# A change to a kernel

A Trainium2 kernel in Tile for eight cores. Each change is traced through the code before it is run; then its result is given, and at the end why.

## The inputs

From the reference program:

~~~python
D_MODEL = 1024
BATCH = 1
SEQ = 2048
DEPTH = 1
CHUNK = 64
GMLP_BLOCK = 128
SB_QBLOCK = 128
MIX_WIDTH = D_MODEL
WIDTH_A = MIX_WIDTH // 2
WIDTH_B = MIX_WIDTH - WIDTH_A
HEAD_DIM = 64
HEADS_A = WIDTH_A // HEAD_DIM
HEADS_B = WIDTH_B // HEAD_DIM
IN_WIDTH = 3 * WIDTH_A + 4 * WIDTH_B
DEEPNORM_ALPHA = (2 * DEPTH) ** 0.25
DEEPNORM_BETA = (8 * DEPTH) ** -0.25
LN_EPS = 1e-5
kernel_name = "hybrid_gmlp_stickbreaking_deepnorm_adaln"
_first_inputs = setup_float32
_narrow_inputs = setup_float32
_drawn_inputs = setup_float32
def setup_float32(seed: int = 0) -> dict:
    key = jax.random.key(0)
    ks = jax.random.split(key, 12)
    f32 = jnp.float32
    x = jax.random.normal(ks[0], (BATCH, SEQ, D_MODEL), f32)
    c = jax.random.normal(ks[1], (BATCH, D_MODEL), f32)
    w_ada = jax.random.normal(ks[2], (DEPTH, D_MODEL, 3 * D_MODEL), f32) * (0.1 * D_MODEL ** -0.5)
    b_ada = jax.random.normal(ks[3], (DEPTH, 3 * D_MODEL), f32) * 0.02
    w_in = jax.random.normal(ks[4], (DEPTH, D_MODEL, IN_WIDTH), f32) * D_MODEL ** -0.5
    ln_v_g = 1.0 + 0.02 * jax.random.normal(ks[5], (DEPTH, WIDTH_A), f32)
    ln_v_b = 0.02 * jax.random.normal(ks[6], (DEPTH, WIDTH_A), f32)
    w_spatial = jax.random.normal(ks[7], (DEPTH, HEADS_A, GMLP_BLOCK, GMLP_BLOCK), f32) * GMLP_BLOCK ** -0.5
    b_spatial = 1.0 + 0.02 * jax.random.normal(ks[8], (DEPTH, HEADS_A, GMLP_BLOCK), f32)
    w_out = jax.random.normal(ks[9], (DEPTH, MIX_WIDTH, D_MODEL), f32) * (MIX_WIDTH ** -0.5 * DEEPNORM_BETA)
    ln_g = 1.0 + 0.02 * jax.random.normal(ks[10], (DEPTH, D_MODEL), f32)
    ln_b = 0.02 * jax.random.normal(ks[11], (DEPTH, D_MODEL), f32)
    return {"x": x, "c": c, "w_ada": w_ada, "b_ada": b_ada, "w_in": w_in,
            "ln_v_g": ln_v_g, "ln_v_b": ln_v_b, "w_spatial": w_spatial, "b_spatial": b_spatial,
            "w_out": w_out, "ln_g": ln_g, "ln_b": ln_b}
def setup_float32(seed=0):
    import zlib
    import numpy as np
    out = dict(_first_inputs(seed))
    spreads = {}
    factors = {'b_ada': 4.771,
     'ln_v_g': 8.0,
     'ln_v_b': 8.0,
     'b_spatial': 8.0,
     'ln_g': 2.923,
     'ln_b': 2.83}
    for name, (base, spread) in spreads.items():
        noise = np.random.default_rng([zlib.crc32(name.encode()), seed]).standard_normal(out[name].shape)
        drawn = base * np.exp(spread * noise) if base else spread * noise
        out[name] = __import__('jax').numpy.asarray(drawn.astype(out[name].dtype))
    for name, factor in factors.items():
        out[name] = (out[name] * factor).astype(out[name].dtype)
    return out
def setup_float32(seed=0):
    out = dict(_narrow_inputs(seed))
    wider = {'ln_v_g': 6.09, 'ln_v_b': 5.61, 'b_spatial': 5.46, 'ln_g': 3.28, 'ln_b': 3.29}
    for name, times in wider.items():
        mean = out[name].mean()
        out[name] = (mean + times * (out[name] - mean)).astype(out[name].dtype)
    return out
def setup_float32(seed=0):
    import zlib
    import numpy as np
    out = dict(_drawn_inputs(seed))
    spreads = {}
    factors = {}
    for name, (base, spread) in spreads.items():
        noise = np.random.default_rng([zlib.crc32(name.encode()), seed]).standard_normal(out[name].shape)
        drawn = base * np.exp(spread * noise) if base else spread * noise
        out[name] = __import__('jax').numpy.asarray(drawn.astype(out[name].dtype))
    for name, factor in factors.items():
        out[name] = (out[name] * factor).astype(out[name].dtype)
    return out
def setup_inputs():
    return {k: jnp.asarray(v).astype(jnp.bfloat16) for k, v in setup_float32(0).items()}
~~~

## The kernel

This version passes the check below.

~~~python
import concourse.bass as bass
import concourse.tile as tile
from concourse import mybir
BF = mybir.dt.bfloat16
F32 = mybir.dt.float32
I32 = mybir.dt.int32
AF = mybir.ActivationFunctionType
OP = mybir.AluOpType
AX = mybir.AxisListType
ET = mybir.EngineType
GROUPS = [list(range(8))]
ALPHA = 2.0 ** 0.25
ALPHA_HI = 1.1875
EPS = 1e-5
def input_shard_spec():
    ax = ("core_a", "core_b", "hbm")
    return {
        "w_ada": (None, None, ax),
        "b_ada": (None, ax),
        "ln_v_g": (None, ax),
        "ln_v_b": (None, ax),
        "w_spatial": (None, ax, None, None),
        "b_spatial": (None, ax, None),
    }
def rsqrt(nc, pool, var, n, tag):
    ve = pool.tile([128, n], F32, name=f"ve_{tag}")
    nc.vector.tensor_scalar(ve[:], var, 0.0, EPS, OP.max, OP.add)
    sh = pool.tile([128, n], I32, name=f"sh_{tag}")
    nc.vector.tensor_scalar(sh[:], ve[:].bitcast(I32), 1, None, OP.arith_shift_right)
    y = pool.tile([128, n], F32, name=f"y_{tag}")
    nc.vector.tensor_scalar(y[:].bitcast(I32), sh[:], -1.0, float(0x5F3759DF), OP.mult, OP.add)
    t = pool.tile([128, n], F32, name=f"t_{tag}")
    for _ in range(2):
        nc.vector.tensor_tensor(t[:], y[:], y[:], OP.mult)
        nc.vector.tensor_tensor(t[:], t[:], ve[:], OP.mult)
        nc.vector.tensor_scalar(t[:], t[:], -0.5, 1.5, OP.mult, OP.add)
        nc.vector.tensor_tensor(y[:], y[:], t[:], OP.mult)
    return y
def kernel(tc: tile.TileContext, ins: dict, outs: list) -> None:
    nc = tc.nc
    with (
        tc.sbuf_pool(name="const", bufs=1) as cp,
        tc.sbuf_pool(name="work", bufs=3) as wp,
        tc.psum_pool(name="ps", bufs=1) as pp,
        tc.manual_schedule(engines={ET.PE, ET.Activation, ET.DVE}),
    ):
        body(tc, nc, ins, outs, cp, wp, pp)
def body(tc, nc, ins, outs, cp, wp, pp):
    out = outs[0]
    mm = nc.tensor.matmul
    dve = nc.vector
    act = nc.scalar
    pid = nc.partition_id()
    x = ins["x"][0]
    w_in = ins["w_in"][0]
    w_out = ins["w_out"][0]
    early = tc.sbuf_pool(name="early", bufs=1)
    ep = early.__enter__()
    crow = cp.tile([8, 128], BF, name="crow")
    bada = cp.tile([3, 128], BF, name="bada")
    wada = ep.tile([128, 8, 384], BF, name="wada")
    nc.sync.dma_start(out=crow[:], in_=ins["c"][0].rearrange("(k p) -> k p", p=128))
    nc.sync.dma_start(out=bada[:], in_=ins["b_ada"][0].rearrange("(j p) -> j p", p=128))
    nc.sync.dma_start(out=wada[:], in_=ins["w_ada"][0].rearrange("(k p) n -> p k n", p=128))
    wt = ep.tile([128, 8, 448], BF, name="wt")
    w_in_v = w_in.rearrange("(k p) n -> p k n", p=128)
    def load_w(i, sec):
        return nc.sync.dma_start(out=wt[:, :, i * 64 : (i + 1) * 64], in_=w_in_v[:, :, bass.ds(pid * 64 + sec * 512, 64)])
    xs = ep.tile([128, 16, 1024], BF, name="xs")
    def load_x(t):
        return nc.sync.dma_start(out=xs[:, t : t + 2, :], in_=x[t * 128 : (t + 2) * 128, :].rearrange("(t p) d -> p t d", p=128))
    load_x(0)
    load_w(0, 3)
    load_w(1, 4)
    load_x(2)
    ident = cp.tile([128, 128], BF, name="ident")
    nc.gpsimd.memset(ident[:], 0.0)
    nc.gpsimd.affine_select(out=ident[:], in_=ident[:], pattern=[[-1, 128]], compare_op=OP.not_equal,
                            fill=1.0, base=0, channel_multiplier=1)
    ones = cp.tile([128, 128], BF, name="ones")
    dve.memset(ones[:], 1.0)
    kT = cp.tile([128, 2048], BF, name="kT")
    qT = cp.tile([128, 2048], BF, name="qT")
    dve.memset(kT[64:128, :], 0.0)
    dve.memset(qT[64:128, :], 0.0)
    vpad = cp.tile([128, 16, 128], BF, name="vpad")
    dve.memset(vpad[:, :, 0:64], 0.0)
    ptc = pp.tile([128, 8], BF, name="ptc", tag="misc", bufs=1)
    nc.tensor.transpose(ptc[:], crow[:], ident[:8, :8])
    cT = cp.tile([128, 8], BF, name="cT")
    dve.tensor_copy(cT[:], ptc[:])
    pm = pp.tile([128, 3], F32, name="pm", tag="misc", bufs=1)
    for j in range(3):
        mm(pm[:, j : j + 1], bada[:], ident[:3, j : j + 1], start=True, stop=False)
        for k in range(8):
            mm(pm[:, j : j + 1], wada[:, k, j * 128 : (j + 1) * 128], cT[:, k : k + 1], start=False, stop=(k == 7))
    modr = cp.tile([128, 3], F32, name="modr")
    gate_inst = dve.tensor_copy(modr[:], pm[:])
    modall = cp.tile([128, 8, 3], F32, name="modall")
    with tc.collective(replica_groups=GROUPS, shared_outs=[modall[:]], sems=1) as cc:
        inc = cc.remote_dma_broadcast_einops(modall[:], modr[:], remote_sem=cc.sems[0], repeat="R p f -> S p R f")
        cc.wait_inc(cc.sems[0], inc, acquire=[modall[:]])
    modf = modall[:].rearrange("p r f -> p (r f)")
    late_loads = [load_x(4), load_x(6), load_x(8), load_x(10), load_x(12), load_x(14)]
    late_loads += [load_w(4, 0), load_w(5, 1), load_w(6, 5), load_w(2, 2), load_w(3, 6)]
    for ld in late_loads:
        tc.add_manual_dep(ld.ins, gate_inst.ins.name, mybir.DependencyInfo(mybir.DependencyClass.Sync, mybir.DependencyReason.DATA), reason="queue order")
    lnvg = cp.tile([128, 64], BF, name="lnvg")
    lnvb = cp.tile([128, 64], BF, name="lnvb")
    wsp = cp.tile([128, 128], BF, name="wsp")
    bsp = cp.tile([128, 1], BF, name="bsp")
    nc.sync.dma_start(out=lnvg[:], in_=ins["ln_v_g"][0].partition_broadcast(128))
    nc.sync.dma_start(out=lnvb[:], in_=ins["ln_v_b"][0].partition_broadcast(128))
    nc.sync.dma_start(out=wsp[:], in_=ins["w_spatial"][0, 0])
    nc.sync.dma_start(out=bsp[:], in_=ins["b_spatial"][0, 0].rearrange("(p o) -> p o", o=1))
    wo = cp.tile([128, 8, 1024], BF, name="wo")
    nc.sync.dma_start(out=wo[0:64], in_=w_out[0:512, :].rearrange("(h p) n -> p h n", p=64))
    nc.sync.dma_start(out=wo[64:128], in_=w_out[512:1024, :].rearrange("(h p) n -> p h n", p=64))
    xr = cp.tile([128, 2, 1024], BF, name="xr")
    for c in range(4):
        nc.sync.dma_start(out=xr[(c % 2) * 64 : (c % 2) * 64 + 64, c // 2, :], in_=x[bass.ds(pid * 64 + c * 512, 64), :])
    lng = cp.tile([128, 512], BF, name="lng")
    lnb = cp.tile([128, 512], BF, name="lnb")
    for nh in range(2):
        for dst, nm in ((lng, "ln_g"), (lnb, "ln_b")):
            nc.sync.dma_start(out=dst[nh * 64 : nh * 64 + 64, :], in_=ins[nm][0, nh * 512 : (nh + 1) * 512].partition_broadcast(64))
    cs = cp.tile([128, 16, 128], BF, name="cs")
    nc.gpsimd.memset(cs[:, :, 0:64], 0.0)
    nc.gpsimd.memset(cs[:, :, 64:128], 1.0)
    for b in (64, 96):
        v = cs[:, :, b : b + 32]
        nc.gpsimd.affine_select(out=v, in_=v, pattern=[[1, 16], [-1, 32]], compare_op=OP.is_gt, fill=0.0, base=0, channel_multiplier=0)
    for b in (64, 96):
        v = kT[b : b + 16, :].rearrange("p (t f) -> p t f", f=128)
        nc.gpsimd.affine_select(out=v, in_=v, pattern=[[-1, 16], [0, 128]], compare_op=OP.not_equal,
                                fill=-1.0, base=0, channel_multiplier=1)
    tri = cp.tile([128, 128], BF, name="tri")
    nc.gpsimd.memset(tri[:], -1.0)
    nc.gpsimd.affine_select(out=tri[:], in_=tri[:], pattern=[[-1, 128]], compare_op=OP.is_ge,
                            fill=0.0, base=0, channel_multiplier=1)
    vcap = cp.tile([128, 128], BF, name="vcap")
    nc.gpsimd.memset(vcap[:], 3.0e38)
    nc.gpsimd.affine_select(out=vcap[:], in_=vcap[:], pattern=[[1, 128]], compare_op=OP.is_gt,
                            fill=0.0, base=0, channel_multiplier=-1)
    onesc = cp.tile([128, 128], BF, name="onesc")
    nc.gpsimd.memset(onesc[:], 1.0 / 128.0)
    ida = []
    for i, val in enumerate((ALPHA_HI, ALPHA - ALPHA_HI)):
        a = cp.tile([128, 128], BF, name=f"ida{i}")
        nc.gpsimd.tensor_scalar(a[:], ident[:], val, None, OP.mult)
        ida.append(a)
    pair = cp.tile([128, 128], F32, name="pair")
    nc.gpsimd.memset(pair[:], 0.0)
    for base in (0, 64, -64):
        nc.gpsimd.affine_select(out=pair[:], in_=pair[:], pattern=[[-1, 128]], compare_op=OP.not_equal,
                                fill=0.5, base=base, channel_multiplier=1)
    xT = cp.tile([128, 8, 2048], BF, name="xT")
    def tr(t):
        px = pp.tile([128, 8, 128], BF, name="px", tag="px", bufs=2)
        for k in range(8):
            nc.tensor.transpose(px[:, k, :], xs[:, t, k * 128 : (k + 1) * 128], ident[:])
        dst = xT[:, :, t * 128 : (t + 1) * 128]
        if t % 2 == 0:
            dve.tensor_copy(dst, px[:])
        else:
            act.copy(dst, px[:])
    for t in range(6):
        tr(t)
    shT = cp.tile([128, 8], BF, name="shT")
    sc1 = cp.tile([128, 8], F32, name="sc1")
    dve.tensor_scalar(sc1[:], modf[:, 8:16], 1.0, None, OP.add)
    dve.tensor_copy(shT[:], modf[:, 0:8])
    ws = cp.tile([128, 8, 448], BF, name="ws")
    def scale_w(lo, hi, eng):
        for k in range(8):
            eng.tensor_scalar(ws[:, k, lo:hi], wt[:, k, lo:hi], sc1[:, k : k + 1], None, OP.mult)
    scale_w(0, 128, dve)
    colb = cp.tile([128, 2], F32, name="colb")
    def col_bias(g, f):
        pb = pp.tile([128, 1], F32, name="pb", tag="misc", bufs=1)
        for k in range(8):
            mm(pb[:], wt[:, k, g * 128 : (g + 1) * 128], shT[:, k : k + 1], start=(k == 0), stop=(k == 7))
        dve.tensor_copy(colb[:, g : g + 1], pb[:])
    zs = cp.tile([128, 2048], BF, name="zs")
    ug = cp.tile([128, 16, 128], BF, name="ug")
    fill = []
    def add(cost, f):
        fill.append((cost, f))
    def unit_col(c, g):
        cols = slice(c * 512, (c + 1) * 512)
        p = [None]
        def step(k):
            def f():
                if k == 0:
                    p[0] = pp.tile([128, 512], F32, name="pcol", tag="pp", bufs=2)
                mm(p[0][:], ws[:, k, g * 128 : (g + 1) * 128], xT[:, k, cols], start=(k == 0), stop=(k == 7))
                if k == 7:
                    if g == 0:
                        dve.tensor_scalar(qT[0:64, cols], p[0][0:64, :], colb[0:64, 0:1], 0.125, OP.add, OP.mult)
                        dve.tensor_scalar(kT[0:64, cols], p[0][64:128, :], colb[64:128, 0:1], None, OP.add)
                    else:
                        dve.tensor_scalar(zs[:, cols], p[0][:], colb[:, 1:2], 0.5, OP.add, OP.mult)
            return f
        for k in range(8):
            add(512, step(k))
    rowb = cp.tile([128, 192], BF, name="rowb")
    def unit_row(t):
        p = [None]
        def step(j, k):
            def f():
                if j == 0 and k == 0:
                    p[0] = pp.tile([128, 2, 192], F32, name="prow", tag="pp", bufs=2)
                mm(p[0][:, j, :], xT[:, k, (t + j) * 128 : (t + j + 1) * 128], ws[:, k, 256:448], start=(k == 0), stop=False)
                if k == 7:
                    mm(p[0][:, j, :], onesc[:], rowb[:], start=False, stop=True)
                    if j == 1:
                        dve.tensor_copy(ug[:, t : t + 2, :], p[0][:, :, 0:128])
                        dve.tensor_copy(vpad[:, t : t + 2, 64:128], p[0][:, :, 128:192])
            return f
        for j in range(2):
            for k in range(8):
                add(192, step(j, k))
    def bias_rows():
        scale_w(256, 448, dve)
        shB = ep.tile([128, 8, 128], BF, name="shB")
        dve.tensor_copy(shB[:], shT[:].unsqueeze(2).to_broadcast([128, 8, 128]))
        pbr = pp.tile([128, 192], F32, name="pbr", tag="misc", bufs=1)
        for k in range(8):
            mm(pbr[:], shB[:, k, :], wt[:, k, 256:448], start=(k == 0), stop=(k == 7))
        dve.tensor_copy(rowb[:], pbr[:])
    def bias_z():
        scale_w(128, 256, dve)
        col_bias(1, None)
    lp = [None]
    L = {}
    def late_loads2():
        early.__exit__(None, None, None)
        late = tc.sbuf_pool(name="late", bufs=1, reuse_waits="tile")
        lp[0] = late.__enter__()
        L["pool"] = late
        dg = lp[0].tile([128, 8, 128], BF, name="dg")
        for j in range(8):
            nc.gpsimd.tensor_scalar(dg[:, j, :], ident[:], modf[:, 16 + j : 17 + j], None, OP.mult)
        gb = lp[0].tile([128, 1024], BF, name="gb")
        for n in range(2):
            pg = pp.tile([128, 512], F32, name="pg", tag="misc", bufs=1)
            mm(pg[:], ones[:], dg[:, n * 4 : n * 4 + 4, :], start=True, stop=True)
            dve.tensor_scalar(gb[:, n * 512 : (n + 1) * 512], pg[:], 1.0, None, OP.add)
        L["gb"] = gb
        L.update(wog=wo, xr=xr, lng=lng, lnb=lnb)
    def scale_wo(i):
        h, s = i // 2, slice((i % 2) * 512, (i % 2) * 512 + 512)
        dve.tensor_tensor(wo[:, h, s], wo[:, h, s], L["gb"][:, s], OP.mult)
    mixT = cp.tile([128, 2048], BF, name="mixT")
    def gmlp_a():
        l = lp[0]
        act.activation(ug[:, :, 64:128], ug[:, :, 64:128], AF.Gelu_apprx_tanh)
        act.activation(ug[:, :, 0:64], ug[:, :, 0:64], AF.Gelu_apprx_tanh)
        va = ug[:, :, 64:128]
        st = l.tile([128, 2, 16], F32, name="st")
        sqf = l.tile([128, 16, 64], F32, name="sqf")
        dve.tensor_reduce(st[:, 0, :], va, AX.X, OP.add)
        dve.tensor_tensor(sqf[:], va, va, OP.mult)
        dve.tensor_reduce(st[:, 1, :], sqf[:], AX.X, OP.add)
        stall = l.tile([128, 8, 32], F32, name="stall")
        with tc.collective(replica_groups=GROUPS, shared_outs=[stall[:]], sems=1) as cc:
            inc = cc.remote_dma_broadcast_einops(stall[:], st[:].rearrange("p a b -> p (a b)"), remote_sem=cc.sems[0],
                                                 repeat="R p f -> S p R f")
            cc.wait_inc(cc.sems[0], inc, acquire=[stall[:]])
        L["stall"] = stall
    def gmlp_b():
        l = lp[0]
        stall = L["stall"]
        va = ug[:, :, 64:128]
        tot = l.tile([128, 32], F32, name="tot")
        dve.tensor_reduce(tot[:], stall[:].rearrange("p r f -> p f r"), AX.X, OP.add)
        dve.tensor_scalar(tot[:], tot[:], 1.0 / 512.0, None, OP.mult)
        mu = tot[:, 0:16]
        var = l.tile([128, 16], F32, name="var")
        dve.tensor_tensor(var[:], mu, mu, OP.mult)
        dve.tensor_tensor(var[:], tot[:, 16:32], var[:], OP.subtract)
        rstd = rsqrt(nc, l, var[:], 16, "v")
        vh = l.tile([128, 16, 64], F32, name="vh")
        vhb = l.tile([128, 16, 64], BF, name="vhb")
        B3 = [128, 16, 64]
        dve.tensor_tensor(vh[:], va, mu.unsqueeze(2).to_broadcast(B3), OP.subtract)
        dve.tensor_tensor(vh[:], vh[:], rstd[:].unsqueeze(2).to_broadcast(B3), OP.mult)
        dve.tensor_tensor(vh[:], vh[:], lnvg[:].unsqueeze(1).to_broadcast(B3), OP.mult)
        dve.tensor_tensor(vhb[:], vh[:], lnvb[:].unsqueeze(1).to_broadcast(B3), OP.add)
        L["vhb"] = vhb
        nc.gpsimd.memset(wsp[0:64, 64:128], 0.0)
        bspf = l.tile([128, 1], F32, name="bspf")
        nc.gpsimd.tensor_copy(bspf[:], bsp[:])
        L["bspf"] = bspf
        L["wspT"] = l.tile([128, 128], BF, name="wspT")
        L["pgate"] = l.tile([128, 16, 64], BF, name="pgate")
    def gmlp_w():
        pw = pp.tile([128, 128], BF, name="pw", tag="misc", bufs=1)
        nc.tensor.transpose(pw[:], wsp[:], ident[:])
        dve.tensor_copy(L["wspT"][:], pw[:])
    def gmlp_mix(h):
        pg_ = L["pgate"]
        pmx = pp.tile([128, 8, 64], F32, name="pmx", tag="px", bufs=2)
        mm(pmx[:], L["wspT"][:], L["vhb"][:, h * 8 : (h + 1) * 8, :], start=True, stop=True)
        dve.scalar_tensor_tensor(pg_[:, h * 8 : (h + 1) * 8, :], pmx[:], L["bspf"][:], ug[:, h * 8 : (h + 1) * 8, 0:64],
                                 OP.add, OP.mult)
    def gmlp_t(h):
        pg_ = L["pgate"]
        pt = pp.tile([64, 8, 128], BF, name="pt", tag="px", bufs=2)
        for j in range(8):
            nc.tensor.transpose(pt[:, j, :], pg_[:, h * 8 + j, :], ident[:])
        cols = slice(h * 1024, (h + 1) * 1024)
        dve.tensor_tensor(mixT[0:64, cols], pt[:].rearrange("p a b -> p (a b)"), zs[0:64, cols], OP.mult)
    def silu(c):
        cols = slice(c * 512, (c + 1) * 512)
        th = wp.tile([128, 512], F32, name="th", bufs=2)
        act.activation(th[:], zs[:, cols], AF.Tanh)
        dve.scalar_tensor_tensor(zs[:, cols], th[:], 1.0, zs[:, cols], OP.add, OP.mult)
    col_bias(0, None)
    unit_col(0, 0)
    for _, f in fill:
        f()
    fill.clear()
    for c in range(1, 4):
        for t in range(4 * c, 4 * c + 4):
            if t >= 6:
                add(1024, lambda t=t: tr(t))
        unit_col(c, 0)
    add(1536, bias_rows)
    for t in range(0, 16, 2):
        unit_row(t)
    add(0, bias_z)
    add(0, late_loads2)
    add(0, gmlp_a)
    for c in range(4):
        unit_col(c, 1)
    total = sum(c for c, _ in fill)
    sps = {}
    pcs = {}
    def colsum(c, t, first, last):
        off = max(0, t - 4 * c) * 128
        if first:
            pcs[c] = pp.tile([128, 512], F32, name="pc", tag=("pc", "misc")[0], bufs=1)
        mm(pcs[c][:, off:], cs[:, t, :], sps[c, t][:], start=first, stop=last)
        if last:
            pc = pcs[c]
            cols = slice(c * 512, (c + 1) * 512)
            dve.tensor_copy(qT[64:96, cols], pc[64:96, :])
            hi = wp.tile([128, 512], BF, name="hi", bufs=2)
            dve.tensor_copy(hi[96:128, :], pc[96:128, :])
            dve.tensor_tensor(qT[96:128, cols], pc[96:128, :], hi[96:128, :], OP.subtract)
    def order(c):
        return [*range(4 * c, 4 * c + 4), *range(0, 4 * c)]
    blocks = [(c, t) for c in range(4) for t in order(c)]
    done = 0.0
    pend = []
    nwo = 0
    for i, (c, t) in enumerate(blocks):
        off = max(0, t - 4 * c) * 128
        pz = pp.tile([128, 512], F32, name="pzA", tag="pz", bufs=2)
        mm(pz[:, off:], kT[:, t * 128 : (t + 1) * 128], qT[:, c * 512 + off : (c + 1) * 512], start=True, stop=True)
        sp = cp.tile([128, 512 - off], BF, name=f"sp_{c}_{t}")
        sps[c, t] = sp
        act.activation(sp[:], pz[:, off:], AF.Softplus)
        if t >= 4 * c:
            nc.gpsimd.affine_select(out=sp[:, 0:128], in_=sp[:, 0:128], pattern=[[1, 128]], compare_op=OP.is_gt,
                                    fill=0.0, base=0, channel_multiplier=-1)
        pend.append((c, t, t == 4 * c, t == order(c)[-1]))
        goal = total * (i + 1) / len(blocks)
        while fill and done < goal:
            cost, f = fill.pop(0)
            f()
            done += cost
        if "gb" in L and nwo < 16:
            scale_wo(nwo)
            nwo += 1
        if len(pend) > 2:
            colsum(*pend.pop(0))
    for _, f in fill:
        f()
    for p in pend:
        colsum(*p)
    while nwo < 16:
        scale_wo(nwo)
        nwo += 1
    gmlp_b()
    gmlp_w()
    pzn = [0]
    pos = {}
    posn = [0]
    def av(c, t, w, off, first, last):
        if first:
            posn[0] += 1
            pos[c] = pp.tile([128, 512], F32, name="po", tag=("pc", "misc")[posn[0] % 2], bufs=1)
        mm(pos[c][:, off:], vpad[:, t, :], w[:, off:], start=first, stop=last)
        if last:
            cols = slice(c * 512, (c + 1) * 512)
            dve.tensor_tensor(mixT[64:128, cols], pos[c][64:128, :], zs[64:128, cols], OP.mult)
            a2a(c)
    recvs = {}
    def a2a(c):
        recv = lp[0].tile([128, 8, 64], BF, name=f"recv{c}")
        recvs[c] = recv
        src = mixT[:, c * 512 : (c + 1) * 512].rearrange("p (s f) -> p s f", f=64)
        with tc.collective(replica_groups=GROUPS, shared_outs=[recv[:]], sems=1) as cc:
            inc = cc.remote_dma_broadcast_einops(recv[:], src, remote_sem=cc.sems[0], rearrange="R p S f -> S p R f")
            cc.wait_inc(cc.sems[0], inc, acquire=[recv[:]])
    pys = {}
    def residual(c):
        py = pp.tile([128, 512], F32, name="py", tag="px", bufs=2)
        pys[c] = py
        for nh in range(2):
            for i in range(2):
                mm(py[nh * 64 : nh * 64 + 64, :], ida[i][:, (c % 2) * 64 : (c % 2) * 64 + 64], L["xr"][:, c // 2, nh * 512 : (nh + 1) * 512],
                   start=(i == 0), stop=False)
    def outproj(c):
        py = pys[c]
        l = lp[0]
        for h in range(8):
            for nh in range(2):
                mm(py[nh * 64 : nh * 64 + 64, :], recvs[c][:, h, :], L["wog"][:, h, nh * 512 : (nh + 1) * 512], start=False, stop=(h == 7))
        bst = l.tile([128, 6], F32, name=f"bst{c}")
        mv = l.tile([128, 2], F32, name=f"mv{c}")
        dve.bn_stats(bst[:], py[:])
        dve.bn_aggr(mv[:], bst[:])
        dve.scalar_tensor_tensor(mv[:, 1:2], mv[:, 0:1], mv[:, 0:1], mv[:, 1:2], OP.mult, OP.add)
        L["mv", c] = mv
    def norm(c):
        l = lp[0]
        py = pys[c]
        ps = pp.tile([128, 2], F32, name="pst", tag="px", bufs=2)
        mm(ps[:], pair[:], L["mv", c][:], start=True, stop=True)
        me = l.tile([128, 2], F32, name=f"me{c}")
        dve.tensor_copy(me[:], ps[:])
        t1 = l.tile([128, 512], F32, name="t1", bufs=2)
        dve.scalar_tensor_tensor(t1[:], py[:], me[:, 0:1], L["lng"][:], OP.subtract, OP.mult)
        var = l.tile([128, 1], F32, name=f"var{c}")
        dve.tensor_tensor(var[:], me[:, 0:1], me[:, 0:1], OP.mult)
        dve.tensor_tensor(var[:], me[:, 1:2], var[:], OP.subtract)
        rs = rsqrt(nc, l, var[:], 1, f"o{c}")
        y = l.tile([128, 512], BF, name="yo", bufs=2)
        dve.scalar_tensor_tensor(y[:], t1[:], rs[:], L["lnb"][:], OP.mult, OP.add)
        yall = l.tile([128, 8, 512], BF, name="yall", bufs=2)
        with tc.collective(replica_groups=GROUPS, shared_outs=[yall[:]], sems=1) as cc:
            inc = cc.remote_dma_broadcast_einops(yall[:], y[:], remote_sem=cc.sems[0], repeat="R p f -> S p R f")
            cc.wait_inc(cc.sems[0], inc, acquire=[yall[:]])
        for nh in range(2):
            nc.sync.dma_start(
                out=out[0, c * 512 : (c + 1) * 512, nh * 512 : (nh + 1) * 512].rearrange("(r p) n -> p r n", p=64),
                in_=yall[nh * 64 : nh * 64 + 64],
            )
    border = [2, 3, 0, 1]
    bl = [(c, t) for c in border for t in order(c)]
    events = {0: [lambda: silu(2)], 1: [lambda: silu(3)], 2: [lambda: silu(0)], 3: [lambda: silu(1)],
              4: [lambda: gmlp_mix(0)], 5: [lambda: gmlp_mix(1)], 7: [lambda: gmlp_t(1)], 8: [lambda: gmlp_t(0)],
              18: [lambda: residual(2)],
              22: [lambda: outproj(2)], 26: [lambda: norm(2)],
              35: [lambda: residual(3)], 37: [lambda: outproj(3)], 39: [lambda: norm(3)]}
    pend = []
    for i, (c, t) in enumerate(bl):
        off = max(0, t - 4 * c) * 128
        pzn[0] += 1
        pz = pp.tile([128, 512], F32, name="pzB", tag=("pz", "pp")[pzn[0] % 2], bufs=2)
        mm(pz[:, off:], kT[:, t * 128 : (t + 1) * 128], qT[:, c * 512 + off : (c + 1) * 512], start=True, stop=False)
        mm(pz[:, off:], tri[:], sps[c, t][:], start=False, stop=True)
        w = wp.tile([128, 512], BF, name="w", bufs=4)
        act.activation(w[:, off:], pz[:, off:], AF.Exp)
        if t >= 4 * c:
            dve.tensor_tensor(w[:, off : off + 128], w[:, off : off + 128], vcap[:], OP.min)
        pend.append((c, t, w, off, t == 4 * c, t == order(c)[-1]))
        if len(pend) > 3:
            av(*pend.pop(0))
        for e in events.get(i, ()):
            e()
    for p in pend:
        av(*p)
    for c in (0, 1):
        residual(c)
        outproj(c)
        norm(c)
    L["pool"].__exit__(None, None, None)
~~~

## The check

Each version is built for the chip and then run in the instruction-level simulator with its race detector on. The run must end, and the outputs must be finite and agree with the reference within bounds. A version can fail by a data race, a semaphore race, a deadlock, NaN or inf, wrong values, a read of memory that it has not written, or a refusal by the build. The simulator fills memory that was never written with NaN and refuses most reads of bytes that still belong to an earlier tile. Tile gives a tile its slot at its first write; tiles of one tag take their slots in the order in which the code first writes them, while other ready work may be reordered; a deadlock over slots is found when the kernel is built.

## Change 1, to the kernel above

~~~diff
--- before.py
+++ after.py
@@ -42,7 +42,7 @@
         tc.sbuf_pool(name="const", bufs=1) as cp,
         tc.sbuf_pool(name="work", bufs=3) as wp,
         tc.psum_pool(name="ps", bufs=1) as pp,
-        tc.manual_schedule(engines={ET.PE, ET.Activation, ET.DVE}),
+        tc.manual_schedule(engines={ET.PE, ET.Activation, ET.DVE, ET.SP}),
     ):
         body(tc, nc, ins, outs, cp, wp, pp)
 def body(tc, nc, ins, outs, cp, wp, pp):
@@ -184,6 +184,7 @@
     zs = cp.tile([128, 2048], BF, name="zs")
     ug = cp.tile([128, 16, 128], BF, name="ug")
     fill = []
+    L = {}
     def add(cost, f):
         fill.append((cost, f))
     def unit_col(c, g):
@@ -195,6 +196,7 @@
                     p[0] = pp.tile([128, 512], F32, name="pcol", tag="pp", bufs=2)
                 mm(p[0][:], ws[:, k, g * 128 : (g + 1) * 128], xT[:, k, cols], start=(k == 0), stop=(k == 7))
                 if k == 7:
+                    L["col", g, c] = True
                     if g == 0:
                         dve.tensor_scalar(qT[0:64, cols], p[0][0:64, :], colb[0:64, 0:1], 0.125, OP.add, OP.mult)
                         dve.tensor_scalar(kT[0:64, cols], p[0][64:128, :], colb[64:128, 0:1], None, OP.add)
@@ -232,21 +234,21 @@
         scale_w(128, 256, dve)
         col_bias(1, None)
     lp = [None]
-    L = {}
+    def gate_rows():
+        dg = ep.tile([128, 8, 128], BF, name="dg")
+        for j in range(8):
+            dve.tensor_scalar(dg[:, j, :], ident[:], modf[:, 16 + j : 17 + j], None, OP.mult)
+        gb = cp.tile([128, 1024], BF, name="gb")
+        for n in range(2):
+            pg = pp.tile([128, 512], F32, name="pg", tag="misc", bufs=1)
+            mm(pg[:], ones[:], dg[:, n * 4 : n * 4 + 4, :], start=True, stop=True)
+            dve.tensor_scalar(gb[:, n * 512 : (n + 1) * 512], pg[:], 1.0, None, OP.add)
+        L["gb"] = gb
     def late_loads2():
         early.__exit__(None, None, None)
         late = tc.sbuf_pool(name="late", bufs=1, reuse_waits="tile")
         lp[0] = late.__enter__()
         L["pool"] = late
-        dg = lp[0].tile([128, 8, 128], BF, name="dg")
-        for j in range(8):
-            nc.gpsimd.tensor_scalar(dg[:, j, :], ident[:], modf[:, 16 + j : 17 + j], None, OP.mult)
-        gb = lp[0].tile([128, 1024], BF, name="gb")
-        for n in range(2):
-            pg = pp.tile([128, 512], F32, name="pg", tag="misc", bufs=1)
-            mm(pg[:], ones[:], dg[:, n * 4 : n * 4 + 4, :], start=True, stop=True)
-            dve.tensor_scalar(gb[:, n * 512 : (n + 1) * 512], pg[:], 1.0, None, OP.add)
-        L["gb"] = gb
         L.update(wog=wo, xr=xr, lng=lng, lnb=lnb)
     def scale_wo(i):
         h, s = i // 2, slice((i % 2) * 512, (i % 2) * 512 + 512)
@@ -267,6 +269,12 @@
             inc = cc.remote_dma_broadcast_einops(stall[:], st[:].rearrange("p a b -> p (a b)"), remote_sem=cc.sems[0],
                                                  repeat="R p f -> S p R f")
             cc.wait_inc(cc.sems[0], inc, acquire=[stall[:]])
+        nc.gpsimd.memset(wsp[0:64, 64:128], 0.0)
+        bspf = l.tile([128, 1], F32, name="bspf")
+        nc.gpsimd.tensor_copy(bspf[:], bsp[:])
+        L["bspf"] = bspf
+        L["wspT"] = l.tile([128, 128], BF, name="wspT")
+        L["pgate"] = l.tile([128, 16, 64], BF, name="pgate")
         L["stall"] = stall
     def gmlp_b():
         l = lp[0]
@@ -288,12 +296,6 @@
         dve.tensor_tensor(vh[:], vh[:], lnvg[:].unsqueeze(1).to_broadcast(B3), OP.mult)
         dve.tensor_tensor(vhb[:], vh[:], lnvb[:].unsqueeze(1).to_broadcast(B3), OP.add)
         L["vhb"] = vhb
-        nc.gpsimd.memset(wsp[0:64, 64:128], 0.0)
-        bspf = l.tile([128, 1], F32, name="bspf")
-        nc.gpsimd.tensor_copy(bspf[:], bsp[:])
-        L["bspf"] = bspf
-        L["wspT"] = l.tile([128, 128], BF, name="wspT")
-        L["pgate"] = l.tile([128, 16, 64], BF, name="pgate")
     def gmlp_w():
         pw = pp.tile([128, 128], BF, name="pw", tag="misc", bufs=1)
         nc.tensor.transpose(pw[:], wsp[:], ident[:])
@@ -321,11 +323,17 @@
     for _, f in fill:
         f()
     fill.clear()
+    for t in range(6, 8):
+        add(1024, lambda t=t: tr(t))
     for c in range(1, 4):
-        for t in range(4 * c, 4 * c + 4):
-            if t >= 6:
-                add(1024, lambda t=t: tr(t))
         unit_col(c, 0)
+        if c < 3:
+            mms = fill[-8:]
+            del fill[-8:]
+            for j in range(4):
+                add(1024, lambda t=4 * c + 4 + j: tr(t))
+                fill.extend(mms[2 * j : 2 * j + 2])
+    add(1024, gate_rows)
     add(1536, bias_rows)
     for t in range(0, 16, 2):
         unit_row(t)
@@ -351,11 +359,15 @@
             dve.tensor_tensor(qT[96:128, cols], pc[96:128, :], hi[96:128, :], OP.subtract)
     def order(c):
         return [*range(4 * c, 4 * c + 4), *range(0, 4 * c)]
-    blocks = [(c, t) for c in range(4) for t in order(c)]
+    blocks = [(c, t) for c in (0, 1, 3, 2) for t in order(c)]
     done = 0.0
     pend = []
     nwo = 0
     for i, (c, t) in enumerate(blocks):
+        while ("col", 0, c) not in L:
+            cost, f = fill.pop(0)
+            f()
+            done += cost
         off = max(0, t - 4 * c) * 128
         pz = pp.tile([128, 512], F32, name="pzA", tag="pz", bufs=2)
         mm(pz[:, off:], kT[:, t * 128 : (t + 1) * 128], qT[:, c * 512 + off : (c + 1) * 512], start=True, stop=True)
@@ -363,18 +375,17 @@
         sps[c, t] = sp
         act.activation(sp[:], pz[:, off:], AF.Softplus)
         if t >= 4 * c:
-            nc.gpsimd.affine_select(out=sp[:, 0:128], in_=sp[:, 0:128], pattern=[[1, 128]], compare_op=OP.is_gt,
-                                    fill=0.0, base=0, channel_multiplier=-1)
+            dve.tensor_tensor(sp[:, 0:128], sp[:, 0:128], vcap[:], OP.min)
         pend.append((c, t, t == 4 * c, t == order(c)[-1]))
         goal = total * (i + 1) / len(blocks)
         while fill and done < goal:
             cost, f = fill.pop(0)
             f()
             done += cost
-        if "gb" in L and nwo < 16:
+        if i >= 20 and nwo < 16:
             scale_wo(nwo)
             nwo += 1
-        if len(pend) > 2:
+        if len(pend) > 3:
             colsum(*pend.pop(0))
     for _, f in fill:
         f()
@@ -383,7 +394,6 @@
     while nwo < 16:
         scale_wo(nwo)
         nwo += 1
-    gmlp_b()
     gmlp_w()
     pzn = [0]
     pos = {}
@@ -449,13 +459,12 @@
                 out=out[0, c * 512 : (c + 1) * 512, nh * 512 : (nh + 1) * 512].rearrange("(r p) n -> p r n", p=64),
                 in_=yall[nh * 64 : nh * 64 + 64],
             )
-    border = [2, 3, 0, 1]
+    border = [3, 2, 0, 1]
     bl = [(c, t) for c in border for t in order(c)]
-    events = {0: [lambda: silu(2)], 1: [lambda: silu(3)], 2: [lambda: silu(0)], 3: [lambda: silu(1)],
-              4: [lambda: gmlp_mix(0)], 5: [lambda: gmlp_mix(1)], 7: [lambda: gmlp_t(1)], 8: [lambda: gmlp_t(0)],
-              18: [lambda: residual(2)],
-              22: [lambda: outproj(2)], 26: [lambda: norm(2)],
-              35: [lambda: residual(3)], 37: [lambda: outproj(3)], 39: [lambda: norm(3)]}
+    events = {0: [lambda: silu(3)], 1: [lambda: silu(2)], 2: [lambda: silu(0)], 3: [lambda: silu(1)],
+              5: [gmlp_b], 9: [lambda: gmlp_mix(1)], 10: [lambda: gmlp_mix(0)], 12: [lambda: gmlp_t(1)], 13: [lambda: gmlp_t(0)],
+              24: [lambda: residual(3)], 26: [lambda: outproj(3)], 29: [lambda: norm(3)],
+              36: [lambda: residual(2)], 37: [lambda: outproj(2)], 39: [lambda: norm(2)]}
     pend = []
     for i, (c, t) in enumerate(bl):
         off = max(0, t - 4 * c) * 128
~~~

### Trace

1. Hunks in order.
 - `manual_schedule` gains `ET.SP`: issue order of the `nc.sync` loads and stores.
 - `L = {}` moves above `unit_col`, whose step k == 7 sets `L["col", g, c]`.
 - `gate_rows` is new: `dg` in `ep`, `gb` in `cp`, `pg` on tag misc, scaling on DVE. `late_loads2` loses that code.
 - The wsp memset, `bspf`, `wspT` and `pgate` move from `gmlp_b` to `gmlp_a`.
 - The fill list is rebuilt: tr(6), tr(7), then transposes of the next column interleaved with `unit_col` matmuls, then `gate_rows`.
 - `blocks` order becomes 0, 1, 3, 2, with a while loop forcing `unit_col(c, 0)`.
 - The Pool mask of `sp` becomes a DVE min with `vcap`. `scale_wo` starts at i >= 20. `pend` depth goes from 2 to 3.
 - `gmlp_b` moves to event 5; `border` and `events` change.

2. SP in program order. The queue starts with crow, bada, wada, x 0–1, w 3 and 4, x 2–3. The late loads follow, each with a manual edge on `gate_inst`. Can SP block on something that it must itself supply later? `gate_inst` copies `pm`, which needs `crow`, `bada`, `wada` and Pool's `ident`; all three loads come first on the queue. Later loads write `cp` tiles without earlier users. The stores read `yall` after its collective. Which engine carries the collective's instructions is not printed. In every printed position, though, send and wait stand after their producers and before the store that consumes them, and all eight cores have the same order. No cycle follows.

3. Fill contents. Before the list, tr(0..5) and `unit_col(0,0)` are emitted. Then come tr(6), tr(7). For c = 1 the eight steps are cut off and re-laid as tr(8), k0, k1, tr(9), k2, k3, tr(10), k4, k5, tr(11), k6, k7. For c = 2 the same with tr(12..15). For c = 3 the plain eight steps. Column 1 reads xT tokens 4–7, column 2 tokens 8–11, column 3 tokens 12–15: each set is emitted earlier. The lambdas bind `t` as a default, so no late binding. While `pcol` is open on tag pp, the transposes use tag px, another bank, so the accumulation group is not cleared. PSUM is pz 2 + pp 2 + px 2 + pc 1 + misc 1 = 8 banks, unchanged.

4. Forced columns. At i = 4, c = 1, the loop pops until `("col", 0, 1)` is set, at its k == 7. At i = 12, c = 3 begins (c = 0 has 4 blocks, c = 1 has 8); the loop pops through `unit_col(3,0)`, which stands behind column 2. Block (3, t) reads kT for t = 12–15 and 0–11, all written. At i = 28, c = 2 is long ready. `("col", 0, 0)` was set by the direct run. The list cannot run empty in this loop, as the flag is always ahead in it or already set.

5. Is `gb` present at i = 20? Costs: tr 2048, column 1 with transposes 8192, column 2 8192, column 3 4096, gate 1024, bias 1536, rows 8·16·192 = 24576, z columns 16384; total 66048. `gate_rows` ends at 23552. The goal at i = 20 is 66048·21/40 = 34675. It has run, so `L["gb"]` exists; `scale_wo` 0–15 runs at i = 20–35, once each.

6. `gate_rows` operands. DVE `tensor_scalar` takes SBUF `ident` and a [128,1] fp32 column of `modf`, writes bf16 `dg`. `pg` is 512 fp32, one bank, read and released before the next `pg`. `dg` lives in `ep`, and `early.__exit__` comes only in `late_loads2`, reached at 49664 of cost, i = 30. Every reader of `wt`, `xs`, `shB` and `dg` is emitted before that, and `reuse_waits="tile"` covers the overlay. `gb` now lies in `cp`, so its `scale_wo` uses before i = 30 touch no late memory.

7. Space. `cp` has sp tiles 34816, xT 32768, wo 16384, ws 7168, seven 4096-byte tiles (kT, qT, vpad, cs, zs, ug, mixT) 28672, xr 4096, gb 2048, lng and lnb 2048, the rest under 5000: about 133000. Work is 10240. Early is 6144 + 7168 + 32768 + 2048 + 2048 = 50176. The sum is near 193000 bytes against about 212992 usable by the Trainium skill's SBUF page. Late is about 41 KiB, below early. It closes.

8. Mask. `vcap` keeps 3.0e38 where column − partition > 0 and holds 0 elsewhere. The removed select kept `sp` under the same condition with fill 0. Softplus is not negative, so min gives the same values. 3.0e38 fits bf16. Both inputs start at partition 0, so the quadrant rule of the VectorE page is met. `vcap` is written by Pool near the start; Tile tracks that edge. DVE waits for ACT, ACT for the PE: all earlier in program order.

9. Column sums with depth 3. Every sp tile has its own name, so a longer `pend` overwrites nothing. Tag pc has one slot; columns are consumed in sequence, so column 1's first `colsum` comes after column 0's readers. Does writing `qT[64:128]` for c disturb pass 1? Its last `colsum` comes after all pass-1 matmuls of c, and other columns stay zero against kT's −1 rows. Swapping 3 and 2 touches disjoint columns.

10. gMLP move. `gmlp_a` runs after `late_loads2`, so `lp[0]` exists. wsp's memset and `bspf` come after their loads through tile dependencies. `gmlp_w` then transposes wsp and writes `L["wspT"]`, which exists under that name. `gmlp_b` at event 5 needs `L["stall"]`, set earlier; it writes `vhb` before `gmlp_mix` at 9 and 10. DVE may stall at event 5 on the gather, but every peer's send of `st` depends only on earlier work.

11. Last pass. `av` of block i − 3 is emitted at i. Column 3 is i = 0–15, its a2a at 18; column 2 is 16–27, a2a at 30; column 0 is 28–31, a2a at 34; column 1 is 32–39, after the loop. The a2a of 3 reads `mixT[0:64]` columns 1536–2047, written by `gmlp_t(1)` at 12, after `silu(3)` at event 0. `gmlp_t(0)` at 13 and all silus at 0–3 precede the rest. outproj(3) at 26 > 18, outproj(2) at 37 > 30: `recvs` exists in both.

12. px slots: pmx 9, 10; pt 12, 13; py(3) 24–29 with pst at 29; py(2) 36–39 with pst. At most two live. `po` alternates misc, pc, misc, pc; `pw` on misc is copied out before. `w` has 4 slots and `av(i)` is emitted at i + 3, before w(i + 4). No slot cycle.

13. Weighing: no fault was found. The riskiest new access is the early use of `gb` and `dg` across the early/late handover, closed by `gb = cp.tile(...)` and by `gate_rows` standing ahead of `late_loads2` in the fill list. The remaining doubt is how SP's fixed order meets the collective's unprinted instructions. The forecast is a pass.

Verdict before the run: it passes the check (chance of passing: 84 in 100).

### Result

The version passed the check.

## Why change 1 passed

A near version read memory that it had not written, or went out of bounds:

~~~text
concourse.bass_interp.WorkerFailure: Worker process crashed during simulation: 1 (exit code 1), 2 (exit code 1), 3 (exit code 1), 4 (exit code 1), 5 (exit code 1), 6 (exit code 1), 7 (exit code 1), 8 (exit code 1)
Worker 1 raised RuntimeError: Attempt to read data for sbuf tensor kT_134 (id: 13) accessed memory that's partially uninitialized
(The other workers' errors are in this exception's `raised`, and on stderr.)
~~~

From that version to this one:

~~~diff
--- before.py
+++ after.py
@@ -185,4 +185,5 @@
     ug = cp.tile([128, 16, 128], BF, name="ug")
     fill = []
+    L = {}
     def add(cost, f):
         fill.append((cost, f))
@@ -196,4 +197,5 @@
                 mm(p[0][:], ws[:, k, g * 128 : (g + 1) * 128], xT[:, k, cols], start=(k == 0), stop=(k == 7))
                 if k == 7:
+                    L["col", g, c] = True
                     if g == 0:
                         dve.tensor_scalar(qT[0:64, cols], p[0][0:64, :], colb[0:64, 0:1], 0.125, OP.add, OP.mult)
@@ -233,5 +235,4 @@
         col_bias(1, None)
     lp = [None]
-    L = {}
     def gate_rows():
         dg = ep.tile([128, 8, 128], BF, name="dg")
@@ -364,4 +365,8 @@
     nwo = 0
     for i, (c, t) in enumerate(blocks):
+        while ("col", 0, c) not in L:
+            cost, f = fill.pop(0)
+            f()
+            done += cost
         off = max(0, t - 4 * c) * 128
         pz = pp.tile([128, 512], F32, name="pzA", tag="pz", bufs=2)
~~~

The weak point is the first pass reading a column of `kT` before its fill has been emitted. The rule comes from the code: without the new loop, the first pass pops fill only `while fill and done < goal`, a pace by cost that knows nothing of columns. SP's fixed order and the move of `gb` are not what the near version's run tests.

The change interleaves the next column's transposes with `unit_col`, so column 1 ends at 2048 + 8192 = 10240. Before block i = 4, which is (1, 4), the goal is 66048·4/40 = 6604.8. Pops stop at 7168, with four of column 1's eight matmuls emitted and no copy into `kT[0:64, cols]`. The first `mm(pz...)` of c = 1 would read `kT` columns 512–639, where only rows 64–127 were set by the memset and the Pool selects. That fits the near version's "partially uninitialized" on `kT_134`. Column 3, now third, would fall short too: before i = 12 pops stop at 19968, and it ends at 22528.

In this version `while ("col", 0, c) not in L:` pops until the k == 7 step has set the flag. The message names `kT` but no block, so i = 4 is likely, not certain. The kernel before the change had no such loop: its column 1 ended at 6144, below its goal of 65024·4/40 = 6502.4.

On a chip. No chip run of this version is shown, and a pass in the simulator leaves that open.

The trace in hindsight. The outcome and the main reason were right. Step 4 decided it: "the loop pops until `("col", 0, 1)` is set" at i = 4, and again for column 3 at i = 12. It did not count what the goal alone gives there, 7168 against 10240 and 19968 against 22528.

Step 13 is false in "The riskiest new access is the early use of `gb` and `dg`": the riskiest is the first pass's read of `kT` and `qT` at i = 4 and i = 12. The near version's run shows such a read of `kT` failing without the `while`; it does not name the block or test `qT`.

Step 2 rested on the collective's unprinted instructions; the pass settles, in the simulator only, that SP's order does not deadlock with them.

To carry over. When filler work paced by a cost goal is reordered or its consumers are, compare the cost at which each producer ends with the goal reached before its first reader, or find the guard that forces it.
